# A change to a kernel

A Trainium2 kernel in Tile. Each change is traced through the code before it is run; then its result is given, and at the end why.

## The inputs

From the reference program:

~~~python
D_MODEL = 2048
BATCH = 1
SEQ = 256
DEPTH = 2
N_MIXERS = 4
HEAD_DIM = 128
N_SB_HEADS = D_MODEL // HEAD_DIM
N_FOX_HEADS = D_MODEL // HEAD_DIM
SWA_HEAD_DIM = 64
N_SWA_HEADS = D_MODEL // SWA_HEAD_DIM
N_SWA_KV_HEADS = N_SWA_HEADS // 8
WINDOW = 128
MLA_HEADS = D_MODEL // 128
Q_LORA = D_MODEL // 4
KV_LORA = D_MODEL // 8
QK_NOPE = 128
QK_ROPE = 64
V_HEAD = 128
ROPE_THETA = 10000.0
MEM_LEN = 256
MEM_HEADS = 4
MEM_HEAD_DIM = 128
D_FF = ((8 * D_MODEL // 3 + 255) // 256) * 256
CONV_WIDTH = 3
NUM_BUCKETS = 32
MAX_DISTANCE = 128
Q_BLOCK = 128
EPS = 1e-6
SB_W = N_SB_HEADS * HEAD_DIM
FOX_W = N_FOX_HEADS * HEAD_DIM
SWA_W = N_SWA_HEADS * SWA_HEAD_DIM
SWA_KV_W = N_SWA_KV_HEADS * SWA_HEAD_DIM
MLA_W = MLA_HEADS * V_HEAD
MEM_W = MEM_HEADS * MEM_HEAD_DIM
kernel_name = 'hybrid_interleaved_sb_fox_swa_mla'
~~~

The reference program's inputs, by name, type and shape:

~~~text
x: float32 [1, 256, 2048]
mem: float32 [1, 256, 2048]
positions: int32 [1, 256]
rel_bias: float32 [32, 32]
attn_norm: float32 [2, 2048]
mem_norm: float32 [2, 2048]
w_mem_kv: float32 [2, 2048, 1024]
ffn_norm: float32 [2, 2048]
ffn_w_up: float32 [2, 2048, 11264]
ffn_conv_w: float32 [2, 3, 11264]
ffn_conv_b: float32 [2, 11264]
ffn_w_down: float32 [2, 5632, 2048]
final_norm: float32 [2048]
sb_w_in: float32 [1, 2048, 6656]
sb_w_out: float32 [1, 2560, 2048]
fox_w_in: float32 [1, 2048, 6672]
fox_b_f: float32 [1, 16]
fox_w_out: float32 [1, 2560, 2048]
swa_w_in: float32 [0, 2048, 3072]
swa_sinks: float32 [0, 32]
swa_w_out: float32 [0, 2560, 2048]
mla_w_in: float32 [0, 2048, 1344]
mla_q_norm: float32 [0, 512]
mla_w_uq: float32 [0, 512, 3072]
mla_kv_norm: float32 [0, 256]
mla_w_ukv: float32 [0, 256, 4096]
mla_w_out: float32 [0, 2560, 2048]
~~~

## The kernel

This version passes the check below.

~~~python
from contextlib import ExitStack
import concourse.bass as bass
import concourse.tile as tile
from concourse import mybir
from concourse._compat import with_exitstack
F32 = mybir.dt.float32
F32R = mybir.dt.float32r
BF16 = mybir.dt.bfloat16
AF = mybir.ActivationFunctionType
ALU = mybir.AluOpType
AX = mybir.AxisListType
P = 128
T = 256
HD = 128
MH = 4
EPS = 1e-6
SCALE = HD ** -0.5
NEG = -1e30
CW = 1024
SPARE = 7
AHEAD = 2
RAW = 7
def thirds(nf):
    a = (nf + 2) // 3
    b = (nf - a + 1) // 2
    return [a, b, nf - a - b]
class Nothing:
    def __getattr__(self, name):
        return self
    def __call__(self, *args, **kwargs):
        return self
    def __getitem__(self, key):
        return self
class Ordered:
    def __init__(self, tc, engine):
        self.tc, self.engine, self.last = tc, engine, None
    def __getattr__(self, name):
        op = getattr(self.engine, name)
        def issue(*args, **kwargs):
            r = op(*args, **kwargs)
            if self.last is not None:
                self.tc.add_manual_dep(r.ins, self.last,
                                       mybir.DependencyInfo(mybir.DependencyClass.NoSync,
                                                            mybir.DependencyReason.DATA), reason="order")
            self.last = r.ins.name
            return r
        return issue
class Late:
    def __init__(self, trunk, items, lo, hi):
        self.trunk, self.items, self.lo, self.hi = trunk, items, lo, hi
    def __len__(self):
        return self.hi - self.lo
    def __iter__(self):
        for i in range(self.lo, self.hi):
            self.trunk.need(self.items, i + 1)
            yield self.items[i]
class Trunk:
    def __init__(self, ctx, tc, a, out, chunks):
        self.a, self.out = a, out
        self.KT = a["xT"].shape[1]
        self.NH = a["wq0"].shape[0]
        self.NF = a["wg0"].shape[0]
        self.chunks, self.dry = (chunks, False) if chunks is not None else ([], True)
        if self.dry:
            no = Nothing()
            self.sp = self.act = self.dve = self.pool = self.pe = no
            self.cp = self.rawp = self.whp = self.wlp = self.slots = no
            self.pairp = self.vp = self.sm = self.rp = self.acc = self.zp = self.misc = no
        else:
            nc = tc.nc
            self.sp, self.act, self.dve, self.pool, self.pe = (
                Ordered(tc, e) for e in (nc.sync, nc.scalar, nc.vector, nc.gpsimd, nc.tensor))
            pool = lambda n, b, **k: ctx.enter_context(tc.tile_pool(name=n, bufs=b, **k))
            psum = dict(space=bass.MemoryType.PSUM)
            self.cp = pool("const", 1)
            self.rawp = pool("raw", RAW)
            self.whp = pool("wh", AHEAD + 1)
            self.wlp = pool("wl", AHEAD + 1)
            self.slots = pool("slots", MH + max(self.NH, self.KT) + SPARE)
            self.pairp = pool("pair", 3)
            self.vp = pool("v", 1)
            self.sm = pool("small", 2)
            self.rp = pool("rp", 2)
            self.acc = pool("acc", 4, **psum)
            self.zp = pool("zp", 1, **psum)
            self.misc = pool("misc", 2, **psum)
        self.n = 0
        self.bg = []
        self.chunk = self.loaded = self.copied = 0
        self.raws, self.ws, self.subs = {}, {}, []
    def nm(self, s):
        self.n += 1
        return f"{s}_{self.n}"
    def slot(self, dt=F32R, n=2 * T):
        return self.slots.tile([P, 2 * T], dt, tag="slot", name=self.nm("s"))[:, :n]
    def pair(self, dt=F32):
        return self.pairp.tile([P, 2, 384], dt, tag="pair", name=self.nm("p"))
    def small(self, tag, shape):
        return self.sm.tile(shape, F32, tag=tag, name=self.nm(tag))
    def acc_bank(self):
        return self.acc.tile([P, 2 * T], F32, tag="acc", name=self.nm("acc"))
    def misc_bank(self):
        return self.misc.tile([P, 2 * T], F32, tag="misc", name=self.nm("misc"))
    def pair_bank(self):
        return self.zp.tile([P, 2, 2 * T], F32, tag="zp", name=self.nm("zp"))
    def load(self, name, shape):
        t = self.cp.tile(shape, F32, tag=name, name=name)
        self.act.dma_start(t, self.a[name])
        return t
    def filled(self, name, value, n=P):
        t = self.cp.tile([P, n], F32, tag=name, name=name)
        self.pool.memset(t, value)
        return t
    def triangle(self, name, dt, op, inside, outside, cm, step, blocks=(0,)):
        n = (blocks[-1] + 1) * P
        t = self.slot(F32, n)
        self.pool.memset(t, inside)
        for b in blocks:
            d = t[:, b * P:(b + 1) * P]
            self.pool.affine_select(out=d, in_=d, compare_op=op, fill=outside, base=0, pattern=[[step, P]],
                                    channel_multiplier=cm)
        r = self.cp.tile([P, n], dt, tag=name, name=name)
        self.dve.tensor_copy(r, t)
        return r
    def consts(self):
        self.gains = self.load("gains", [P, 7, self.KT])
        self.mhalf = self.filled("mhalf", -0.5, 2)
        warm = self.small("ms", [P, 2])
        self.act.copy(warm, self.mhalf)
        self.ones = self.filled("ones", 1.0)
        self.ident = self.filled("ident", 0.0)
        self.pool.affine_select(out=self.ident, in_=self.ident, compare_op=ALU.not_equal, fill=1.0, base=0,
                                pattern=[[-1, P]], channel_multiplier=1)
    def late_consts(self):
        cp = self.cp
        self.cw = self.load("convw", [P, 2, 3, 2 * self.NF])
        self.cb = self.load("convb", [P, 2, 2 * self.NF])
        self.bf = self.load("bf", [P, P])
        self.identb = cp.tile([P, P], BF16, tag="identb", name="identb")
        self.dve.tensor_copy(self.identb, self.ident)
        self.negones = cp.tile([P, P], F32R, tag="negones", name="negones")
        self.dve.tensor_scalar(out=self.negones, in0=self.ones, scalar1=-1.0, scalar2=None, op0=ALU.mult)
        yield
        self.negL = self.triangle("negL", F32R, ALU.is_ge, -1.0, 0.0, 1, -1)
        yield
        self.mstrict = self.triangle("mstrict", BF16, ALU.is_gt, 0.0, NEG, -1, 1, (0, 2))
        yield
        self.mcausal = self.triangle("mcausal", BF16, ALU.is_ge, 0.0, NEG, 1, -1, (0, 1))
        yield
        self.U = self.triangle("U", F32, ALU.is_ge, 1.0, 0.0, -1, 1)
        self.fsum = cp.tile([P, P], F32, tag="fsum", name="fsum")
        self.pool.memset(self.fsum, 0.0)
        for r in (0, 32, 64):
            for i in range(2):
                d = self.fsum[:, r:r + self.NH]
                self.pool.affine_select(out=d, in_=d, compare_op=ALU.not_equal, fill=1.0, base=-i * self.NH,
                                        pattern=[[-1, self.NH]], channel_multiplier=1)
        self.sel = cp.tile([P, self.NH], BF16, tag="sel", name="sel")
        self.pool.memset(self.sel, 0.0)
        for b in (0, 32, 64):
            self.pool.affine_select(out=self.sel, in_=self.sel, compare_op=ALU.not_equal, fill=1.0,
                                    base=-b, pattern=[[-1, self.NH]], channel_multiplier=1)
    def spawn(self, gen, delay=-1):
        self.bg.append([0, gen])
        if delay < 0:
            self.step(self.bg[-1])
        else:
            self.bg[-1][0] = delay
    def step(self, job):
        try:
            job[0] += next(job[1]) or 0
        except StopIteration:
            self.bg.remove(job)
    def tick(self):
        for job in list(self.bg):
            if job[0] > 0:
                job[0] -= 1
            else:
                self.step(job)
        for sub in self.subs:
            sub()
        self.subs = []
    def need(self, res, n):
        while len(res) < n:
            self.tick()
    def drain(self):
        while self.bg:
            self.tick()
    def load_chunk(self, i, pieces=1):
        src = self.chunks[i]
        n = src.shape[-1]
        raw = self.rawp.tile([P, CW], F32, tag="raw", name=self.nm("raw"))[:, :n]
        for j in range(pieces):
            s = slice(j * n // pieces, (j + 1) * n // pieces)
            self.sp.dma_start(raw[:, s], src[:, s])
        self.raws[i] = raw
    def split_chunk(self, i, pieces=1):
        raw = self.raws.pop(i)
        n = raw.shape[-1]
        wh = self.whp.tile([P, CW], F32R, tag="wh", name=self.nm("wh"))[:, :n]
        wl = self.wlp.tile([P, CW], F32R, tag="wl", name=self.nm("wl"))[:, :n]
        def low(s=slice(0, n)):
            self.dve.tensor_tensor(out=wl[:, s], in0=raw[:, s], in1=wh[:, s].bitcast(F32), op=ALU.subtract)
        if pieces == 1:
            self.act.copy(wh, raw)
            self.subs.append(low)
        for j in range(pieces if pieces > 1 else 0):
            s = slice(j * n // pieces, (j + 1) * n // pieces)
            self.act.copy(wh[:, s], raw[:, s])
            low(s)
        self.ws[i] = (wh, wl)
    def stream(self, src):
        if self.dry:
            self.chunks.append(src)
            return Nothing(), Nothing()
        i = self.chunk
        self.chunk += 1
        last = len(self.chunks)
        last_load = min(i + AHEAD + RAW, self.loaded + 2, last)
        while self.loaded < last_load:
            self.load_chunk(self.loaded)
            self.loaded += 1
        while self.copied < min(i + AHEAD + 1, last):
            self.split_chunk(self.copied)
            self.copied += 1
        return self.ws.pop(i)
    def mm(self, out, l, r, start=False, stop=False):
        self.pe.matmul(out, l, r, start=start, stop=stop, skip_group_check=True)
    def mm3(self, out, lh, ll, rh, rl, start, stop):
        self.mm(out, lh, rh, start, False)
        self.mm(out, lh, rl, False, False)
        self.mm(out, ll, rh, False, stop)
    def colmm(self, ps, w, c0, acts, start, stop):
        wh, wl = w
        for i, x in enumerate(acts):
            s = slice((c0 + i) * P, (c0 + i + 1) * P)
            last = stop and i == len(acts) - 1
            self.mm(ps, wh[:, s], x, start and i == 0, last)
            self.mm(ps[:, :T], wl[:, s], x[:, :T], False, last)
            if i % 4 == 3 or i == len(acts) - 1:
                self.tick()
    def col_job(self, src, acts):
        per = CW // P
        for c in range(0, len(acts), per):
            part = acts[c:c + per]
            w = self.stream(src[:, c * P:(c + len(part)) * P])
            if c == 0:
                ps = self.acc_bank()
            self.colmm(ps, w, 0, part, c == 0, c + per >= len(acts))
        return ps
    def row_job(self, src, acts, before=None):
        nch = src.shape[0]
        for c in range(nch):
            wh, wl = self.stream(src[c])
            if before:
                before(c + 2)
            if c == 0:
                pss = [self.acc_bank() for _ in range(2)]
            for i in range(2):
                x = acts[2 * c + i]
                s = slice(i * 512, (i + 1) * 512)
                for b in range(2):
                    self.mm3(pss[b], x[:, b * P:(b + 1) * P], x[:, T + b * P:T + (b + 1) * P],
                             wh[:, s], wl[:, s], c == i == 0, c == nch - 1 and i == 1)
                self.tick()
        return pss
    def high(self, dst, src):
        self.act.copy(dst, src)
    def low(self, dst, src, high):
        self.dve.tensor_tensor(out=dst, in0=src, in1=high.bitcast(F32), op=ALU.subtract)
    def gain_high(self, dst, x, g):
        self.act.activation(dst[:, :T], x, AF.Copy, scale=g)
    def gain_low(self, dst, x, g):
        self.dve.scalar_tensor_tensor(out=dst[:, T:], in0=x, scalar=g, in1=dst[:, :T].bitcast(F32),
                                      op0=ALU.mult, op1=ALU.subtract)
    def new_ssq(self):
        return [self.rp.tile([P, T], F32, tag="ssq", name=self.nm("ssq"), bufs=1)]
    def square(self, ssq, x, k, pool=False):
        sq = ssq[0] if k == 0 else self.slot(F32, T)
        if pool:
            self.pool.tensor_tensor(out=sq, in0=x, in1=x, op=ALU.mult)
        else:
            self.act.activation(sq, x, AF.Square)
        return sq
    def add_square(self, ssq, sq, k, pool=False, keep=False):
        last = k == self.KT - 1
        if k > 0 and not (keep and last):
            (self.pool if pool else self.dve).tensor_tensor(out=ssq[0], in0=ssq[0], in1=sq, op=ALU.add)
        if last:
            ssq.append(sq if keep else None)
    def rnorm(self, ssq, res, scaled=False):
        while len(ssq) < 2:
            yield
        if ssq[1] is None:
            yield 1
        ps = self.misc_bank()
        parts = [sq for sq in ssq if sq is not None]
        for i, sq in enumerate(parts):
            for b in range(2):
                self.mm(ps[:, b:b + 1], sq[:, b * P:(b + 1) * P], self.ones[:, 0:1], i == b == 0, i == len(parts) - 1)
        yield
        ms = self.small("ms", [P, 2])
        self.dve.tensor_scalar(out=ms, in0=ps[:, 0:2], scalar1=1.0 / (self.KT * P), scalar2=EPS,
                               op0=ALU.mult, op1=ALU.add)
        rcol = self.small("rcol", [P, 2])
        self.pool.tensor_tensor(out=rcol, in0=ms, in1=self.mhalf, op=ALU.pow)
        yield
        self.rB_ps = ps = self.misc_bank()
        for b in range(2):
            self.mm(ps[:, b * P:(b + 1) * P], rcol[:, b:b + 1].to_broadcast([P, P]), self.ident, b == 0, True)
        yield
        rB = self.rp.tile([P, T], F32, tag="rB", name=self.nm("rB"))
        self.act.copy(rB, ps[:, :T])
        got = [rcol, rB]
        if scaled:
            rBs = self.rp.tile([P, T], F32, tag="rBs", name=self.nm("rBs"), bufs=1)
            self.dve.tensor_scalar(out=rBs, in0=rB, scalar1=SCALE, scalar2=None, op0=ALU.mult)
            got.append(rBs)
        res.extend(got)
    def halves(self, ps, rB):
        t = self.slot(F32, T)
        self.act.copy(t, ps[:, T:])
        self.dve.tensor_tensor(out=t, in0=ps[:, :T], in1=t, op=ALU.add)
        self.dve.tensor_tensor(out=t, in0=t, in1=rB, op=ALU.mult)
        return t
    def scaled_split(self, dst, ps, res, i):
        while len(res) <= i:
            yield
        t = self.halves(ps, res[i])
        yield
        self.high(dst[:, :T], t)
        yield
        self.low(dst[:, T:], t, dst[:, :T])
    def row_split(self, dst, pss, res):
        while not res:
            yield
        rcol = res[0]
        for b in range(2):
            s = rcol[:, b:b + 1]
            self.act.activation(dst[:, b, 0], pss[b], AF.Copy, scale=s)
            yield
            self.dve.scalar_tensor_tensor(out=dst[:, b, 1], in0=pss[b], scalar=s, in1=dst[:, b, 0].bitcast(F32),
                                          op0=ALU.mult, op1=ALU.subtract)
    def tri_values(self, v, hs, a_h, a_l, os_):
        ps = self.misc_bank()
        for i in range(2):
            q = ps[:, i * T:(i + 1) * T]
            h, l = a_h[:, i], a_l[:, i]
            self.mm3(q, v[:, 0, 0, hs[i]], v[:, 0, 1, hs[i]], h[:, :T], l[:, :T], i == 0, True)
            self.mm3(q[:, P:], v[:, 1, 0, hs[i]], v[:, 1, 1, hs[i]], h[:, T:], l[:, T:], False, True)
        yield from self.outputs(ps, os_)
    def outputs(self, ps, os_):
        yield
        for i, o in enumerate(os_):
            self.high(o[:, :T], ps[:, i * T:(i + 1) * T])
        yield
        for i, o in enumerate(os_):
            self.low(o[:, T:], ps[:, i * T:(i + 1) * T], o[:, :T])
    def sb_pair(self, qs, ks, v, hs, os_):
        z = self.pair_bank()
        for i in range(2):
            q, k = qs[i], ks[i]
            self.mm3(z[:, i, :T], k[:, :P], k[:, T:T + P], q[:, :T], q[:, T:], True, True)
            self.mm3(z[:, i, T:384], k[:, P:T], k[:, T + P:], q[:, P:T], q[:, T + P:], False, True)
        zz = z[:, :, :384]
        yield
        sp = self.pair()
        self.act.activation(sp, zz, AF.Abs)
        yield
        self.act.activation(sp, sp, AF.Exp, scale=-1.0)
        yield
        self.act.activation(sp, sp, AF.Ln, bias=1.0)
        yield
        self.dve.scalar_tensor_tensor(out=sp, in0=zz, scalar=0.0, in1=sp, op0=ALU.max, op1=ALU.add)
        yield
        for b in (0, 2):
            d = sp[:, :, b * P:(b + 1) * P]
            self.pool.affine_select(out=d, in_=d, compare_op=ALU.is_gt, fill=0.0, base=0,
                                    pattern=[[0, 2], [1, P]], channel_multiplier=-1)
        yield
        sh, sl = self.pair(F32R), self.pair(F32R)
        self.high(sh, sp)
        yield
        self.low(sl, sp, sh)
        yield 1
        for i in range(2):
            for s in (sh[:, i], sl[:, i]):
                self.mm(z[:, i, :384], self.negL, s, stop=True)
                self.mm(z[:, i, P:T], self.negones, s[:, T:], stop=True)
            self.mm(z[:, i, :384], self.identb, self.mstrict, stop=True)
        yield
        w = self.pair()
        self.act.activation(w, zz, AF.Exp)
        yield
        ah, al = self.pair(F32R), self.pair(F32R)
        self.high(ah, w)
        yield
        self.low(al, w, ah)
        yield
        yield from self.tri_values(v, hs, ah, al, os_)
    def softmax(self, s, w, parts):
        n = len(parts)
        nmx, den, rec = (self.small(t, [P, 4]) for t in ("nmx", "den", "rec"))
        for i, (h, c) in enumerate(parts):
            self.dve.tensor_reduce(out=nmx[:, i:i + 1], in_=s[:, h, c], axis=AX.X, op=ALU.max, negate=True)
        yield
        for i, (h, c) in enumerate(parts):
            self.act.activation(w[h][:, c], s[:, h, c], AF.Exp, bias=nmx[:, i:i + 1], accum_out=den[:, i:i + 1])
        yield
        self.dve.reciprocal(rec[:, :n], den[:, :n])
        for i, (h, c) in enumerate(parts):
            self.dve.tensor_scalar(out=w[h][:, c], in0=w[h][:, c], scalar1=rec[:, i:i + 1], scalar2=None,
                                   op0=ALU.mult)
        yield 1
    def fox_gates(self, xg, res):
        KT, NH = self.KT, self.NH
        n = KT * NH
        raw = self.slot(F32, n).rearrange("p (k h) -> p k h", h=NH)
        self.sp.dma_start(raw, self.a["wf"])
        while len(res) < 3:
            yield
        rcol = res[0]
        W = 2 * NH
        wfs = []
        for k in range(0, KT, 4):
            wf = self.slot()
            parts = wf.rearrange("p (k r a h) -> p k r a h", k=4, a=2, h=NH)
            src = raw[:, k:k + 4].unsqueeze(2).to_broadcast([P, 4, P // W, NH])
            self.high(parts[:, :, :, 0], src)
            yield
            self.low(parts[:, :, :, 1], src, parts[:, :, :, 0])
            wfs.append(wf)
        yield
        ps = self.misc_bank()
        for k in range(KT):
            self.mm(ps, wfs[k // 4][:, k % 4 * P:(k % 4 + 1) * P], xg[k], k == 0, k == KT - 1)
            if k % 4 == 3:
                yield
        fall = self.slot(F32)
        self.act.copy(fall, ps)
        yield
        ps = self.misc_bank()
        for b in range(2):
            for i in range(2):
                self.mm(ps[:, b * P:(b + 1) * P], fall[:, i * T + b * P:i * T + (b + 1) * P], self.fsum,
                        b == i == 0, i == 1)
        yield
        f, e, low = (self.slot(F32, T).rearrange("p (b r) -> p b r", b=2) for _ in range(3))
        for b in range(2):
            self.dve.scalar_tensor_tensor(out=f[:, b], in0=ps[:, b * P:(b + 1) * P], scalar=rcol[:, b:b + 1],
                                          in1=self.bf, op0=ALU.mult, op1=ALU.add)
        yield
        self.act.activation(e, f, AF.Abs)
        self.act.activation(e, e, AF.Exp, scale=-1.0)
        yield
        self.act.activation(e, e, AF.Ln, bias=1.0)
        self.dve.scalar_tensor_tensor(out=low, in0=f, scalar=0.0, in1=f, op0=ALU.max, op1=ALU.subtract)
        yield
        self.dve.tensor_tensor(out=e, in0=e, in1=low, op=ALU.add)
        yield
        ps = self.misc_bank()
        self.mm(ps[:, :P], e[:, 0], self.U, True, True)
        self.mm(ps[:, P:T], e[:, 0], self.ones, False, False)
        self.mm(ps[:, P:T], e[:, 1], self.U, False, True)
        yield
        c, rest = self.slot(F32, T), self.slot(F32, T)
        self.act.copy(c, ps[:, :T])
        yield
        hi, mid = self.slot(BF16, T), self.slot(BF16, T)
        c3 = self.cp.tile([P, 384], BF16, tag="c3", name="c3")
        self.dve.tensor_copy(hi, c)
        self.dve.tensor_tensor(out=rest, in0=c, in1=hi, op=ALU.subtract)
        self.dve.tensor_copy(mid, rest)
        yield
        self.dve.tensor_tensor(out=c3[:, :T], in0=rest, in1=mid, op=ALU.subtract)
        self.dve.tensor_copy(c3[0:32, :T], hi[0:32])
        self.dve.tensor_copy(c3[32:64, :T], mid[32:64])
        self.dve.tensor_copy(c3[:, T:], c3[:, :P])
        n3 = self.cp.tile([P, T], BF16, tag="n3", name="n3")
        self.dve.tensor_scalar(out=n3, in0=c3[:, :T], scalar1=-1.0, scalar2=None, op0=ALU.mult)
        self.gates = [c3, n3]
    def fox_pair(self, qs, ks, v, hs, os_, h0):
        while not self.gates:
            yield
        c3, n3 = self.gates
        s = self.pair_bank()
        q0, q1, d = slice(0, P), slice(P, T), slice(T, 384)
        for i in range(2):
            q, k, z = qs[i], ks[i], s[:, i]
            sel = self.sel[:, h0 + i:h0 + i + 1]
            self.mm3(z[:, :T], q[:, q1], q[:, T + P:], k[:, :T], k[:, T:], True, True)
            self.mm3(z[:, d], q[:, q0], q[:, T:T + P], k[:, q0], k[:, T:T + P], False, True)
            self.mm(z[:, :T], n3[:, q1], sel.to_broadcast([P, T]), stop=True)
            self.mm(z[:, d], n3[:, q0], sel.to_broadcast([P, P]), stop=True)
            self.mm(z[:, :384], sel.to_broadcast([P, P]), c3, stop=True)
            self.mm(z[:, P:384], self.identb, self.mcausal, stop=True)
        yield
        w = self.pair()
        yield from self.softmax(s, [w[:, i] for i in range(2)],
                                [(i, c) for i in range(2) for c in (slice(0, T), d)])
        pt = self.pair_bank()
        for i in range(2):
            for dst, src in ((0, 2), (1, 0), (2, 1)):
                self.pe.transpose(pt[:, i, dst * P:(dst + 1) * P], w[:, i, src * P:(src + 1) * P], self.ident)
        yield
        ph, pl = self.pair(F32R), self.pair(F32R)
        self.high(ph, pt[:, :, :384])
        yield
        self.low(pl, pt[:, :, :384], ph)
        yield
        yield from self.tri_values(v, hs, ph, pl, os_)
    def mem_pair(self, qs, h0, os_):
        s = self.pair_bank()
        for i in range(2):
            q, k = qs[i], self.memk[h0 + i]
            for b in range(2):
                self.mm3(s[:, i, b * T:(b + 1) * T], q[:, b * P:(b + 1) * P], q[:, T + b * P:T + (b + 1) * P],
                         k[:, :T], k[:, T:], b == 0, True)
        yield
        w = [self.slot(F32) for _ in range(2)]
        yield from self.softmax(s, w, [(i, slice(b * T, (b + 1) * T)) for i in range(2) for b in range(2)])
        pt = self.pair_bank()
        for i in range(2):
            for m in range(2):
                for b in range(2):
                    self.pe.transpose(pt[:, i, m * T + b * P:m * T + (b + 1) * P],
                                      w[i][:, b * T + m * P:b * T + (m + 1) * P], self.ident)
        yield
        ph, pl = [self.slot() for _ in range(2)], [self.slot() for _ in range(2)]
        for i in range(2):
            self.high(ph[i], pt[:, i])
        yield
        for i in range(2):
            self.low(pl[i], pt[:, i], ph[i])
        yield
        ps = self.misc_bank()
        for i in range(2):
            hs = slice((h0 + i) * HD, (h0 + i + 1) * HD)
            for m in range(2):
                mt = slice(m * T, (m + 1) * T)
                self.mm3(ps[:, i * T:(i + 1) * T], self.memv[:, m, 0, hs], self.memv[:, m, 1, hs],
                         ph[i][:, mt], pl[i][:, mt], i == m == 0, m == 1)
        yield from self.outputs(ps, os_)
    def mem_load(self, l, xm):
        KT = self.KT
        ssq = self.new_ssq() if l == 0 else None
        raws = {}
        for k in range(0, KT + 4, 2):
            if k < KT:
                raws[k] = self.slot(F32)
                self.sp.dma_start(raws[k], self.a["memT"][:, k:k + 2, :].rearrange("p a t -> p (a t)"))
            if k < 4:
                yield 2
                continue
            for j in range(2):
                m = k - 4 + j
                src = raws[k - 4][:, j * T:(j + 1) * T]
                g = self.gains[:, 2 + l, m:m + 1]
                t = self.slot()
                self.gain_high(t, src, g)
                if l == 0:
                    self.add_square(ssq, self.square(ssq, src, m, True), m, True)
                yield
                self.gain_low(t, src, g)
                xm.append(t)
            if l == 0:
                yield
        if l == 0:
            res = []
            yield 6
            yield from self.rnorm(ssq, res)
            self.mrcol = self.cp.tile([P, 2], F32, tag="mrcol", name="mrcol")
            self.mrB = self.cp.tile([P, T], F32, tag="mrB", name="mrB")
            yield
            self.dve.tensor_copy(self.mrcol, res[0])
            self.dve.tensor_copy(self.mrB, res[1])
            self.mres.extend([self.mrcol, self.mrB])
    def mem_kv(self, l, xm):
        a = self.a
        self.need(xm, self.KT)
        self.memk = []
        for h in range(MH):
            ps = self.col_job(a[f"wmk{l}"][h], xm)
            t = self.cp.tile([P, 2 * T], F32R, tag=f"memk{h}", name=self.nm("memk"))
            self.spawn(self.scaled_split(t, ps, self.mres, 1))
            self.memk.append(t)
        pss = self.row_job(a[f"wmv{l}"], xm)
        self.memv = self.cp.tile([P, 2, 2, 512], F32R, tag="memv", name=self.nm("memv"))
        self.spawn(self.row_split(self.memv, pss, self.mres))
    def mixer(self, l, ssq, before=None):
        a, xg = self.a, self.xg
        os_, om, xm, res = [], [], [], []
        self.spawn(self.rnorm(ssq, res, True), 15 if before else 2)
        self.spawn(self.mem_load(l, xm), 12 if before else 3)
        if l == 1:
            self.spawn(self.fox_gates(xg, res), 0)
        for g in range(self.NH // 4):
            pss = self.row_job(a[f"wv{l}"][g], xg, before if g == 0 else None)
            if before and g == 0:
                self.spawn(self.late_consts())
            v = self.vp.tile([P, 2, 2, 512], F32R, tag="v", name=self.nm("v"))
            self.spawn(self.row_split(v, pss, res))
            for p in range(2):
                qs, ks, hs, oo = [], [], [], []
                for i in range(2):
                    h = 4 * g + 2 * p + i
                    for name, dst, r in (("wq", qs, 2), ("wk", ks, 1)):
                        ps = self.col_job(a[f"{name}{l}"][h], xg)
                        dst.append(self.slot())
                        self.spawn(self.scaled_split(dst[-1], ps, res, r))
                    hs.append(slice((2 * p + i) * HD, (2 * p + i + 1) * HD))
                    oo.append(self.slot())
                os_.extend(oo)
                if l == 0:
                    self.spawn(self.sb_pair(qs, ks, v, hs, oo), 2)
                else:
                    self.spawn(self.fox_pair(qs, ks, v, hs, oo, 4 * g + 2 * p), 2)
            if g == 0:
                self.mem_kv(l, xm)
        for p in range(MH // 2):
            qs, oo = [], []
            for i in range(2):
                ps = self.col_job(a[f"wqm{l}"][2 * p + i], xg)
                qs.append(self.slot())
                self.spawn(self.scaled_split(qs[-1], ps, res, 2))
                oo.append(self.slot())
            om.extend(oo)
            self.spawn(self.mem_pair(qs, 2 * p, oo), 2 if p else 3)
        return os_, om
    def project(self, parts, done):
        for n0 in range(0, self.KT, 4):
            pss = []
            for i, (src, per, acts) in enumerate(parts):
                last = i == len(parts) - 1
                for j in range(0, 4, per):
                    w = self.stream(src(n0 + j))
                    for m in range(per):
                        if i == 0:
                            pss.append(self.acc_bank())
                        self.colmm(pss[j + m], w, m * len(acts), acts, i == 0, last)
                        if last:
                            self.spawn(self.add_to_x(n0 + j + m, pss[j + m], done))
    def add_to_x(self, n, ps, done):
        x = self.x[:, n]
        for half in (ps[:, T:], ps[:, :T]):
            self.dve.tensor_tensor(out=x, in0=half, in1=x, op=ALU.add)
        if done:
            yield
            yield from done(n)
    def next_norm(self, g):
        ssq = self.new_ssq()
        def done(n):
            x, gain = self.x[:, n], self.gains[:, g, n:n + 1]
            self.gain_high(self.xg[n], x, gain)
            sq = self.square(ssq, x, n)
            yield
            self.gain_low(self.xg[n], x, gain)
            self.add_square(ssq, sq, n)
        return ssq, done
    def final_norm(self):
        ssq = self.new_ssq()
        def done(n):
            x = self.x[:, n]
            sq = self.square(ssq, x, n)
            self.act.activation(x, x, AF.Copy, scale=self.gains[:, 6, n:n + 1])
            if n < self.KT - 1:
                yield
            self.add_square(ssq, sq, n, keep=True)
        return ssq, done
    def conv(self, ps, rn, l, j):
        while len(rn) < 2:
            yield
        u = self.halves(ps, rn[1])
        yield
        w = lambda t: self.cw[:, l, t, j:j + 1]
        c = self.slot(F32, T)
        self.act.activation(c, u, AF.Identity, scale=w(2), bias=self.cb[:, l, j:j + 1])
        yield
        for d in (1, 2):
            self.dve.scalar_tensor_tensor(out=c[:, d:], in0=u[:, :T - d], scalar=w(2 - d), in1=c[:, d:],
                                          op0=ALU.mult, op1=ALU.add)
        yield
        return c
    def gate(self, ps, rn, l, j, out):
        s = yield from self.conv(ps, rn, l, j)
        self.act.activation(s, s, AF.Silu)
        out.append(s)
    def value(self, ps, rn, l, j, gate, hid):
        c = yield from self.conv(ps, rn, l, self.NF + j)
        while not gate:
            yield
        self.dve.tensor_tensor(out=c, in0=c, in1=gate[0], op=ALU.mult)
        yield
        h = self.slot()
        self.high(h[:, :T], c)
        yield
        self.low(h[:, T:], c, h[:, :T])
        hid.append(h)
    def ffn(self, l, ssq):
        a = self.a
        rn, hid = [], []
        self.spawn(self.rnorm(ssq, rn), 2)
        lo = up = 0
        for t, n in enumerate(thirds(self.NF)):
            while up < min(lo + n + 2, self.NF):
                g = []
                self.spawn(self.gate(self.col_job(a[f"wg{l}"][up], self.xg), rn, l, up, g))
                self.spawn(self.value(self.col_job(a[f"wu{l}"][up], self.xg), rn, l, up, g, hid))
                up += 1
            c = min((n + 1) // 2, CW // P)
            src = a[f"wd{l}{t}"]
            done = None
            if t == 2:
                ssq, done = self.next_norm(1) if l == 0 else self.final_norm()
            first, rest = Late(self, hid, lo, lo + c), Late(self, hid, lo + c, lo + n)
            self.project([(lambda m: src[m][:, :c * P], 1, first), (lambda m: src[m][:, c * P:], 1, rest)],
                         done)
            lo += n
        return ssq
    def start(self):
        KT = self.KT
        ssq = self.new_ssq()
        def fetch(p):
            if 2 * p < KT:
                self.sp.dma_start(self.x[:, 2 * p:2 * p + 2], self.a["xT"][:, 2 * p:2 * p + 2])
        def prepare(p):
            for k in (2 * p, 2 * p + 1) if 2 * p < KT else ():
                x, g = self.x[:, k], self.gains[:, 0, k:k + 1]
                self.gain_high(self.xg[k], x, g)
                self.gain_low(self.xg[k], x, g)
                self.add_square(ssq, self.square(ssq, x, k, k < 4 or k % 2 == 1), k, True)
        if not self.dry:
            for c in range(5):
                fetch(c)
                self.load_chunk(c, 2 if c == 0 else 1)
            for p in range(5, KT // 2):
                fetch(p)
        for c in range(2):
            prepare(c)
            if not self.dry:
                self.split_chunk(c, 2)
        self.loaded, self.copied = 5, 2
        return ssq, prepare
    def run(self):
        KT = self.KT
        self.x = self.cp.tile([P, KT, T], F32, tag="x", name="x")
        xg = self.cp.tile([P, KT, 2 * T], F32R, tag="xg", name="xg")
        self.xg = [xg[:, k] for k in range(KT)]
        self.gates, self.mres = [], []
        self.consts()
        ssq, before = self.start()
        half = min(8, self.NH)
        for l in range(2):
            os_, om = self.mixer(l, ssq, before if l == 0 else None)
            ssq, done = self.next_norm(4 + l)
            wo, wom = self.a[f"wo{l}"], self.a[f"wom{l}"]
            parts = [(lambda n: wo[n][:, :half * P], 1, os_[:half])]
            if self.NH > half:
                parts.append((lambda n: wo[n][:, half * P:], 1, os_[half:]))
            parts.append((lambda n: wom[n // 2], 2, om))
            self.project(parts, done)
            ssq = self.ffn(l, ssq)
        res = []
        self.drain()
        self.spawn(self.rnorm(ssq, res))
        self.drain()
        rB = self.rB_ps[:, :T].unsqueeze(1)
        n = 0
        for w in (1, 2, 3, 3, 3, 2, 2):
            xs = self.x[:, n:n + w]
            self.dve.tensor_tensor(out=xs, in0=xs, in1=rB.to_broadcast([P, w, T]), op=ALU.mult)
            self.sp.dma_start(self.out[:, n:n + w], xs)
            n += w
@with_exitstack
def trunk_kernel(ctx, tc, arrays, out):
    order = Trunk(ctx, tc, arrays, out, None)
    order.run()
    Trunk(ctx, tc, arrays, out, order.chunks).run()
def pack(i):
    import numpy as np
    f = {k: np.asarray(v) for k, v in i.items()}
    D = f["x"].shape[-1]
    KT = D // P
    NH = D // HD
    FF = f["ffn_w_down"].shape[1]
    NF = FF // P
    MW = MH * HD
    def cols(w):
        K, N = w.shape
        return np.ascontiguousarray(w.reshape(K // P, P, N // P, P).transpose(2, 1, 0, 3)).reshape(N // P, P, K)
    def rows(w):
        K, N = w.shape
        t = w.reshape(K // (2 * P), 2, P, N // 512, 512).transpose(3, 0, 2, 1, 4)
        return np.ascontiguousarray(t).reshape(N // 512, K // (2 * P), P, 1024)
    def act(x):
        return np.ascontiguousarray(x[0].T.reshape(KT, P, T).transpose(1, 0, 2))
    def vec(g):
        return g.reshape(g.shape[:-1] + (-1, P))
    o = {"xT": act(f["x"]), "memT": act(f["mem"])}
    g = np.concatenate([f["attn_norm"], f["mem_norm"], f["ffn_norm"], f["final_norm"][None]])
    o["gains"] = np.ascontiguousarray(vec(g).transpose(2, 0, 1))
    o["convw"] = np.ascontiguousarray(vec(f["ffn_conv_w"]).transpose(3, 0, 1, 2))
    o["convb"] = np.ascontiguousarray(vec(f["ffn_conv_b"]).transpose(2, 0, 1))
    bf = np.zeros((P, P), np.float32)
    for r in (0, 32, 64):
        bf[:, r:r + NH] = f["fox_b_f"]
    o["bf"] = bf
    fox = f["fox_w_in"][0]
    o["wf"] = np.ascontiguousarray(fox[:, 3 * D:3 * D + NH].reshape(KT, P, NH).transpose(1, 0, 2))
    for l, (w, wo, qm) in enumerate(((f["sb_w_in"][0], f["sb_w_out"][0], 3 * D),
                                     (fox, f["fox_w_out"][0], 3 * D + NH))):
        o[f"wq{l}"] = cols(w[:, :D])
        o[f"wk{l}"] = cols(w[:, D:2 * D])
        o[f"wv{l}"] = rows(w[:, 2 * D:3 * D])
        o[f"wqm{l}"] = cols(w[:, qm:qm + MW])
        kv = f["w_mem_kv"][l]
        o[f"wmk{l}"] = cols(kv[:, :MW])
        o[f"wmv{l}"] = rows(kv[:, MW:])[0]
        o[f"wo{l}"] = cols(wo[:D])
        m = cols(wo[D:])
        o[f"wom{l}"] = np.ascontiguousarray(m.reshape(KT // 2, 2, P, MW).transpose(0, 2, 1, 3)).reshape(KT // 2, P, 2 * MW)
        up = f["ffn_w_up"][l]
        o[f"wg{l}"] = cols(up[:, :FF])
        o[f"wu{l}"] = cols(up[:, FF:])
        lo = 0
        for t, n in enumerate(thirds(NF)):
            o[f"wd{l}{t}"] = cols(f["ffn_w_down"][l][lo * P:(lo + n) * P])
            lo += n
    return o
def kernel(**inputs):
    import numpy as np
    import concourse.bacc as bacc
    from concourse.bass_utils import run_bass_kernel_spmd
    arrays = pack(inputs)
    nc = bacc.Bacc("TRN2", target_bir_lowering=False, num_devices=1)
    aps = {k: nc.dram_tensor(f"in_{k}", v.shape, mybir.dt.from_np(v.dtype), kind="ExternalInput").ap()
           for k, v in arrays.items()}
    shape = arrays["xT"].shape
    out = nc.dram_tensor("out_y", shape, F32, kind="ExternalOutput").ap()
    with tile.TileContext(nc) as tc:
        trunk_kernel(tc, aps, out)
    r = run_bass_kernel_spmd(nc, [{f"in_{k}": v for k, v in arrays.items()}], core_ids=[0])
    y = r.results[0]["out_y"]
    KT = shape[1]
    return np.ascontiguousarray(y.transpose(1, 0, 2).reshape(KT * P, T).T)[None]
~~~

## The check

Each version is built for the chip and then run in the instruction-level simulator with its race detector on. The run must end, and the outputs must be finite and agree with the reference within bounds. A version can fail by a data race, a semaphore race, a deadlock, NaN or inf, wrong values, a read of memory that it has not written, or a refusal by the build. The simulator fills memory that was never written with NaN and refuses most reads of bytes that still belong to an earlier tile. Tile gives a tile its slot at its first write; tiles of one tag take their slots in the order in which the code first writes them, while other ready work may be reordered; a deadlock over slots is found when the kernel is built. The race detector takes semaphore waits and drains, with what follows from them, as order. Queue order serves between TensorE's matmuls and transposes, except in the row-tile case below; on another engine it does not order a compute instruction's write after an earlier compute instruction's read, whatever the distance. It also counts as data races, when nothing orders them, two engines on one PSUM bank and 32-partition quadrant, reads included; two matmuls from different row tiles of one tiling mode into one bank and quadrant; and two Pool instructions in which different Q7 cores both read or both write the same 16 partitions, the cores being counted from each operand's start partition. A wait on an engine's compute instruction covers its earlier compute instructions. Most reads of SBUF or PSUM bytes last written under another tensor's name are refused, padding included.

## Change 1, to the kernel above

~~~diff
--- before.py
+++ after.py
@@ -292,7 +292,7 @@
         while len(ssq) < 2:
             yield
         if ssq[1] is None:
-            yield 1
+            yield 2
         ps = self.misc_bank()
         parts = [sq for sq in ssq if sq is not None]
         for i, sq in enumerate(parts):
@@ -625,7 +625,7 @@
                 self.spawn(self.scaled_split(qs[-1], ps, res, 2))
                 oo.append(self.slot())
             om.extend(oo)
-            self.spawn(self.mem_pair(qs, 2 * p, oo), 2 if p else 3)
+            self.spawn(self.mem_pair(qs, 2 * p, oo), 2 if p else 5)
         return os_, om
     def project(self, parts, done):
         for n0 in range(0, self.KT, 4):
~~~

### Trace

1. The diff, hunk by hunk.
 - `rnorm`: `yield 1` becomes `yield 2` when `ssq[1] is None`. This moves its two `misc_bank()` tiles, `ms`, `rcol`, `rB` and `res` one tick later.
 - `mixer`: the delay of the first `mem_pair` goes from 3 to 5. This moves its two `pair_bank()` tiles (tag `zp`, `bufs=1`, one slot of two PSUM banks), `w`, `ph`, `pl`, its `misc` bank and the writes of `om[0:2]` two ticks later. No shape or index changes.

2. Tick rules. `spawn(gen, d)` stores d. `tick` decrements while `job[0] > 0`, so the first step comes on tick d+1 after the spawn. A bare `yield` resumes on the next tick, and `yield 1` resumes two ticks later.

3. `rnorm` in `ffn`: could the later `rn` starve the four `acc` slots? It is spawned with 2, so it steps on tick 3. The last `done` calls `add_square` by about tick 2. With `yield 2` the sums come on tick 6, `ms` on 7, the broadcast on 8 and `rn` on 9. A `col_job` has 16 acts in two chunks of 8, with ticks at i=3 and i=7, so 4 ticks. The fifth `acc` tile after `ffn` begins is written after 16 ticks. The readers `halves(ps, rn[1])` have been issued near tick 9 or 10, so this suspicion closes. In the mixer of layer 1, `row_job` alone gives 8 chunks x 2 = 16 ticks before `row_split` needs `res`, which closes as well.

4. `om` in `project`: could a `colmm` read `om` before it is written? In the first group the two `os_` parts come first: 2 x 4 jobs x 2 ticks = 16 ticks. Let T be the tick of the first `mem_pair` spawn. `project` begins at T+8, so `om` is first read after T+24. The first pair would write its last half at T+16 and the second at T+21. In code order the writes precede the reads.

5. `zp` before the memory pairs: the last head pair is spawned at T-8 with delay 2. For fox, `s` is written at T-5 and last read at T-3 by the exp; `pt` is written at T and read by `low` at T+2. The first memory pair starts at T+6 now, so no overlap arises for fox. For `sb_pair` (layer 0), z at T-5, Abs T-4, Exp T-3, Ln T-2, the `ALU.max` op T-1, select T, `high` T+1, `low` T+2, `yield 1`, matmuls T+4, final exp T+5. The new T+6 start is after that.

6. First memory pair, delay 5: `s` at T+6, `nmx` T+7, exp T+8, `reciprocal` and scaling T+9 with `yield 1`, `pt = self.pair_bank()` and transposes T+11, `self.high(ph[i], pt[:, i])` T+12, `self.low(pl[i], pt[:, i], ph[i])` T+13.
 Second memory pair: two `col_job` calls later, so spawned at T+8 with delay 2: `s` matmuls at T+11, `tensor_reduce` into `nmx` at T+12, exp T+13.
 With the old delay 3 the first pair had `pt` at T+9, `high` T+10 and `low` T+11. The earlier entry in `bg` runs first in a tick, so that `low` preceded the second pair's `s`.

7. Now at T+11 the first pair's transposes write `pt`, then the second pair's `s` wants the same single slot. Is that only a wait, or a cycle? The slot is free only after both readers of `pt`. `high` on the scalar engine at T+12 can run. `low` at T+13 goes through `self.dve.tensor_tensor`. The `Ordered` wrapper chains every vector instruction to its predecessor with `add_manual_dep`. At T+12 that chain received the second pair's `tensor_reduce(... in_=s[:, h, c] ...)`, before the T+13 `low`.

8. The chain: `tensor_reduce` needs the second pair's `s` matmuls; those need the `zp` slot; the slot needs the release of `pt`; the release needs the first pair's `low`; `low` must follow `tensor_reduce` on the vector engine. This closes on itself. The manual dependencies forbid the scheduler from moving `low` ahead, and `bufs=1` leaves no other slot. It happens already in layer 0, where the same `mixer` lines run.

9. Does a different tick count escape it? No `need` tick lies between the two spawns, and `stream` never ticks. The 8 ticks are fixed by `colmm` for KT=16. The dry pass uses `Nothing` and is unaffected.

10. Weighing: the `rnorm` change looks harmless, and `om` stays written before use. The delay change makes a certain cycle over the `zp` slot through the vector order, met while the kernel is built and before any value is computed. The forecast is a deadlock found by the build.

Verdict before the run: it deadlocks (chance of passing: 3 in 100).

### Result

The version deadlocked.

~~~text
DeadlockException: Deadlock detected!
Tile zp_680_3823 (needed by I-3824, InstMatmult from kernel.py::40) is waiting for a slot of tag 'zp' of pool 'zp' (bufs=1); all of that tag's slots are held by zp_679_3814.
Tile wh_691_3862 (needed by I-3864, InstTensorCopy from kernel.py::40) is waiting for a slot of tag 'wh' of pool 'wh' (bufs=3); all of that tag's slots are held by wh_659_3712, wh_672_3768, wh_676_3802.
Tile raw_695_3907 (needed by I-3908, InstDMACopy from kernel.py::40) is waiting for a slot of tag 'raw' of pool 'raw' (bufs=7); all of that tag's slots are held by raw_638_3600, raw_644_3629, raw_650_3667, raw_658_3710, raw_671_3766, raw_675_3800, raw_690_3860.
If the tiles on a line above must be live at the same time, raise bufs= for their tag or give some of them another tag.
  line 840, in kernel: with tile.TileContext(nc) as tc:
~~~

## Trying a fix

Steps 7 and 8 hold: zp_679_3814, the first pair's `pt`, fills the one `zp` slot (`bufs=1`), and I-3824 needs zp_680_3823 for the second pair's `s`. The `wh` and `raw` lines are the blocked stream behind it. The second start must follow the first `low`.

~~~diff
--- before.py
+++ after.py
@@ -626,5 +626,5 @@
                 oo.append(self.slot())
             om.extend(oo)
-            self.spawn(self.mem_pair(qs, 2 * p, oo), 2 if p else 5)
+            self.spawn(self.mem_pair(qs, 2 * p, oo), 4 if p else 5)
         return os_, om
     def project(self, parts, done):
~~~

With delay 4 the second `s` comes at T+13, after the first pair's `low` in that tick, and its `tensor_reduce` at T+14, so the vector chain no longer closes a cycle. Both changed delays stay. The second pair now ends at T+23, one tick before `om` can be read after T+24. About 24 of 27 `slot` buffers are live near T+12. A pass is likely; the thin margin is the main risk. Chance of passing: 90 in 100.

The patched version passed the check.

The run confirms that the cycle is gone with delays 4 and 5 and `yield 2` all kept; the patched version was not run on a chip. The patch cures the fault but gives up two ticks of the second pair's start. The cause says the second start "must follow the first `low`": only its `tensor_reduce` must, and by the count delay 3 would do that too. That the `wh` and `raw` waits follow is likely.

## Why change 1 failed

The deciding rule is one slot plus a forced vector order: the last reader of the held tile must be issued before the first vector instruction that needs the waiting tile. `bufs=1` and the `add_manual_dep` in `Ordered` bring it about. Before the change, the first pair's delay of 3 put its `low` at T+11, one tick ahead of the second pair's `tensor_reduce` at T+12.

On a chip. The build stops while the instructions are being ordered, so no program exists and nothing reaches a chip.

The trace in hindsight. Steps 6 to 8 decided it. The recount agrees on the 8 ticks between spawns and on `sb_pair` ending its `z` reads at T+5. In the failing version `om` is written by T+16 and T+21; in the patched version the second pair ends at T+23, still before the first read after T+24.

Step 3 followed `rnorm` in `ffn` and in layer 1, not in layer 0's mixer. The patched version keeps `yield 2`, so that line builds no deadlock there either. Step 8's claim that layer 0 meets the cycle first is likely, since the message names no layer.

To carry over. When a delay of a background job changes and the jobs share a one-slot tag under a forced engine order, tabulate each job's ticks and check that every reader of the held tile is issued before the first instruction on its own engine that needs the waiting tile, directly or through another instruction. Within one tick the earlier entry in `bg` issues first.
